# A change to a kernel

A Trainium2 kernel in Tile for eight cores. Each change is traced through the code before it is run; then its result is given, and at the end why.

## The inputs

From the reference program:

~~~python
D_MODEL = 1024
BATCH = 1
SEQ = 1024
DEPTH = 1
M_HEADS = 4
M_QK_DIM = 128
M_V_DIM = 256
M_QK = M_HEADS * M_QK_DIM
M_WIDTH = M_HEADS * M_V_DIM
M_CHUNK = 64
CONV_WIDTH = 4
A_HEADS = 8
A_HEAD_DIM = 64
A_V_DIM = 2 * A_HEAD_DIM
A_QK = A_HEADS * 2 * A_HEAD_DIM
A_WIDTH = A_HEADS * A_V_DIM
Q_BLOCK = 128
ROPE_THETA = 500000.0
ROPE_DIMS = A_HEAD_DIM // 4
EPS = 1e-6
SPLIT_SIZES = (2 * M_QK, M_WIDTH, 4 * M_HEADS, M_WIDTH, M_WIDTH, A_QK, A_QK, A_WIDTH, A_WIDTH, 2 * D_MODEL)
IN_COLS = sum(SPLIT_SIZES)
kernel_name = "hybrid_mlstm_diffattn_gated_block"
_drawn_inputs = setup_float32
def setup_float32(seed: int = 0) -> dict:
    key = jax.random.key(0)
    ks = jax.random.split(key, 16)
    f32 = jnp.float32
    nrm = lambda k, shp, s: (jax.random.normal(k, shp, f32) * s)
    x = nrm(ks[0], (BATCH, SEQ, D_MODEL), 1.0)
    pre_norm_g = 1.0 + nrm(ks[1], (DEPTH, D_MODEL), 0.02)
    w_in = nrm(ks[2], (DEPTH, D_MODEL, IN_COLS), D_MODEL ** -0.5)
    conv_w = nrm(ks[3], (DEPTH, CONV_WIDTH, 2 * M_QK), CONV_WIDTH ** -0.5)
    conv_b = nrm(ks[4], (DEPTH, 2 * M_QK), 0.02)
    f_base = jnp.linspace(3.0, 6.0, M_HEADS, dtype=f32)
    zero = jnp.zeros((M_HEADS,), f32)
    gate_base = jnp.stack([zero, f_base, zero, f_base])[None]
    gate_b = gate_base + nrm(ks[5], (DEPTH, 4, M_HEADS), 0.1)
    m_norm_g = 1.0 + nrm(ks[6], (DEPTH, M_WIDTH), 0.02)
    lambda_qk = nrm(ks[7], (DEPTH, 4, A_HEAD_DIM), 0.1)
    a_norm_g = 1.0 + nrm(ks[8], (DEPTH, A_V_DIM), 0.02)
    w_branch_m = nrm(ks[9], (DEPTH, M_WIDTH, D_MODEL), M_WIDTH ** -0.5)
    w_branch_a = nrm(ks[10], (DEPTH, A_WIDTH, D_MODEL), A_WIDTH ** -0.5)
    b_merge = nrm(ks[11], (DEPTH, 2 * D_MODEL), 0.02)
    w_out = nrm(ks[12], (DEPTH, D_MODEL, D_MODEL), D_MODEL ** -0.5)
    post_norm_g = 1.0 + nrm(ks[13], (DEPTH, D_MODEL), 0.02)
    return {"x": x, "pre_norm_g": pre_norm_g, "w_in": w_in, "conv_w": conv_w, "conv_b": conv_b,
            "gate_b": gate_b, "m_norm_g": m_norm_g, "lambda_qk": lambda_qk, "a_norm_g": a_norm_g,
            "w_branch_m": w_branch_m, "w_branch_a": w_branch_a, "b_merge": b_merge, "w_out": w_out,
            "post_norm_g": post_norm_g}
def setup_float32(seed=0):
    import zlib
    import numpy as np
    out = dict(_drawn_inputs(seed))
    spreads = {}
    factors = {'conv_b': 7.969, 'm_norm_g': 7.125, 'a_norm_g': 4.69, 'b_merge': 8.0, 'post_norm_g': 3.88}
    for name, (base, spread) in spreads.items():
        noise = np.random.default_rng([zlib.crc32(name.encode()), seed]).standard_normal(out[name].shape)
        drawn = base * np.exp(spread * noise) if base else spread * noise
        out[name] = __import__('jax').numpy.asarray(drawn.astype(out[name].dtype))
    for name, factor in factors.items():
        out[name] = (out[name] * factor).astype(out[name].dtype)
    return out
def setup_inputs():
    return {k: jnp.asarray(v).astype(jnp.bfloat16) for k, v in setup_float32(0).items()}
~~~

## The kernel

This version passes the check below. Parts that the changes do not touch are left out, as marked.

~~~python
import numpy as np
import concourse.bass as bass
import concourse.tile as tile
from concourse import mybir
from concourse.masks import make_identity
from concourse.kernels.custom_comms.mesh import tile_mesh_alltoall_device
from concourse.replica_groups import get_cc_xor_peer_info
F32 = mybir.dt.float32
BF = mybir.dt.bfloat16
ALU = mybir.AluOpType
ACTF = mybir.ActivationFunctionType
AX = mybir.AxisListType
GROUPS = [list(range(8))]
EPS = 1e-6
LAM_INIT = 0.2
def input_shard_spec():
    return {}
def bc(ap, axis, n):
    u = ap.unsqueeze(axis)
    shape = list(u.shape)
    shape[axis] = n
    return u.to_broadcast(shape)
def rope_tables():
    inv = 500000.0 ** (-np.arange(0, 16, 2, dtype=np.float32) / 16.0)
    ang = np.arange(1024, dtype=np.float32)[:, None] * inv[None, :]
    cs = np.stack([np.cos(ang), np.sin(ang)], axis=1).astype(np.float32)
    return np.ascontiguousarray(cs.reshape(8, 128, 2, 8).transpose(1, 2, 0, 3))
def kernel(tc, ins, outs):
    nc = tc.nc
    V, S, G, T, SY = nc.vector, nc.scalar, nc.gpsimd, nc.tensor, nc.sync
    out = outs[0]
    pid = nc.partition_id()
    x, w_in = ins["x"], ins["w_in"]
    head = pid // 2
# ... lines 35 to 41 stand in the diff
        tc.psum_pool(name="ps", bufs=1) as pp,
    ):
        def mm(name="mm"):
            return pp.tile([128, 512], F32, name=name, tag="mm", bufs=2)
        def tpt():
            return pp.tile([128, 1024], BF, name="tp", tag="tp", bufs=1)
        xt = cp.tile([128, 8, 1024], BF, name="xt", tag="xt")
        xr = x[0].rearrange("(t p) d -> p t d", p=128)
        wTq = cp.tile([128, 8, 1, 128], BF, name="wTq", tag="wTq")
        wTg = cp.tile([128, 8, 2, 128], BF, name="wTg")
        wN = cp.tile([128, 8, 912], BF, name="wN", tag="wN")
        wN1, wN2 = wN[:, :, 0:400], wN[:, :, 400:912]
        def wcol(off, n=128):
            return w_in[0, :, bass.ds(off, n)].rearrange("(k p) c -> p k c", p=128)
        g8r = cp.tile([8, 128], BF, name="g8r")
        cw_b = cp.tile([128, 4], BF, name="cw_b")
        cb_r = cp.tile([1, 128], BF, name="cb_r")
        rope = cp.tile([128, 2, 8, 8], F32, name="rope")
        gb_b = cp.tile([128, 4], BF, name="gb_b")
        bm_b = cp.tile([128, 2], BF, name="bm_b")
        ng_b = cp.tile([128, 2], BF, name="ng_b")
        lqk_b = cp.tile([128, 4, 64], BF, name="lqk_b")
        xo = cp.tile([128, 1024], BF, name="xo")
        pg_b = cp.tile([128, 1024], BF, name="pg_b")
        SY.dma_start(out=xt[:, 0, :], in_=xr[:, 0, :])
        S.dma_start(out=xt[:, 1, :], in_=xr[:, 1, :])
        SY.dma_start(out=g8r[:], in_=ins["pre_norm_g"][0].rearrange("(k p) -> k p", p=128))
        SY.dma_start(out=xt[:, 2, :], in_=xr[:, 2, :])
        for b in range(3):
            SY.dma_start(out=wN1[:, :, b * 128:(b + 1) * 128], in_=wcol(4112 + 1024 * b + pid * 128))
        SY.dma_start(out=wN1[:, :, 384:400], in_=w_in[0, :, 2048:2064].rearrange("(k p) c -> p k c", p=128))
        SY.dma_start(out=xt[:, 3, :], in_=xr[:, 3, :])
        SY.dma_start(out=gb_b[:], in_=ins["gate_b"][0:1, :, bass.ds(head, 1)].rearrange("o g h -> o (g h)").to_broadcast([128, 4]))
        SY.dma_start(out=xt[:, 4:6, :], in_=xr[:, 4:6, :])
        SY.dma_start(out=xt[:, 6:8, :], in_=xr[:, 6:8, :])
        SY.dma_start(out=wTq[:, :, 0, :], in_=wcol(qkoff))
        SY.dma_start(out=cw_b[:], in_=ins["conv_w"][0, :, bass.ds(qkoff, 128)].rearrange("j c -> c j"))
        SY.dma_start(out=cb_r[:], in_=ins["conv_b"][0:1, bass.ds(qkoff, 128)])
        SY.dma_start(out=lqk_b[:], in_=ins["lambda_qk"][0:1].rearrange("o a b -> o (a b)").to_broadcast([128, 256]))
# ... lines 81 to 83 left out
        SY.dma_start(out=ng_b[:, 0:1], in_=ins["m_norm_g"][0:1, bass.ds(pid * 128, 128)].rearrange("o c -> c o"))
        SY.dma_start(out=ng_b[:, 1:2], in_=ins["a_norm_g"][0:1, :].rearrange("o c -> c o"))
        SY.dma_start(out=rope[:], in_=rope_dram[:])
# ... lines 87 to 91 left out
        SY.dma_start(out=w_ba[:], in_=ins["w_branch_a"][0].rearrange("(k p) c -> p k c", p=128))
        w_bm = cp.tile([128, 8, 1024], BF, name="w_bm")
        SY.dma_start(out=w_bm[:], in_=ins["w_branch_m"][0].rearrange("(k p) c -> p k c", p=128))
        SY.dma_start(out=xo[:], in_=x[0, bass.ds(pid * 128, 128), :])
        SY.dma_start(out=pg_b[:], in_=ins["post_norm_g"][0:1, :].to_broadcast([128, 1024]))
        ident = cp.tile([128, 128], BF, name="ident")
# ... lines 98 to 100 left out
        identf = cp.tile([128, 128], F32, name="identf")
        onesf = cp.tile([128, 128], F32, name="onesf")
# ... lines 103 to 105 left out
        tri = cp.tile([128, 2, 128], BF, name="tri")
# ... lines 107 to 111 left out
        def warmup(n):
            for _ in range(n):
                T.matmul(warm[:, 0:128], ident[:], ident[:], start=True, stop=True)
        gcol = cp.tile([128, 8], F32, name="gcol")
# ... lines 116 to 118 left out
        xnT = cp.tile([128, 8, 1024], BF, name="xnT", tag="xnT")
        def xsq(t):
            junk = wp.tile([128, 1024], BF, name="junk", tag="b2", bufs=3)
            if t == 0:
                V.scalar_tensor_tensor(junk[:], xt[:, t, :], 1.0 / 1024, xt[:, t, :], ALU.mult, ALU.mult,
                                       accum_out=ssq[:, t:t + 1])
            else:
                S.activation(junk[:], xt[:, t, :], ACTF.Square, scale=1.0 / 32, accum_out=ssq[:, t:t + 1])
        def xrs(t):
            G.tensor_scalar(var[:, t:t + 1], ssq[:, t:t + 1], EPS, None, ALU.add)
            G.tensor_tensor(rst[:, t:t + 1], var[:, t:t + 1], mhalf[:, 0:1], ALU.pow)
        def xdg(t):
            dg = wp.tile([128, 128], BF, name="dg", bufs=3)
            V.tensor_scalar(dg[:], ident[:], rst[:, t:t + 1], None, ALU.mult)
            return dg
        def xtrans(t, dg):
            tx = pp.tile([128, 8, 128], F32, name="tx", tag="S", bufs=2)
            for k in range(8):
                T.matmul(tx[:, k, :], xt[:, t, k * 128:(k + 1) * 128], dg[:], start=True, stop=True)
            return tx
        def xevac(t, tx):
            V.tensor_tensor(xnT[:, :, t * 128:(t + 1) * 128], tx[:], bc(gcol[:], 2, 128), ALU.mult)
        qk2 = cp.tile([128, 2, 1024], BF, name="qk2", tag="qk2")
        qpad = cp.tile([128, 1028], BF, name="qpad", tag="qpad")
        mine = cp.tile([128, 1024], BF, name="mine", tag="hx")
        theirs = cp.tile([128, 1024], BF, name="theirs", tag="hb")
        V.memset(qpad[:, 0:2], 0.0)
        V.memset(qpad[:, 1026:1028], 0.0)
        def proj_T(w, b, hf):
            ps = mm()
            for k in range(8):
                T.matmul(ps[:], w[:, k, b, :], xnT[:, k, hf * 512:(hf + 1) * 512], start=(k == 0), stop=(k == 7))
            return ps
        def qk_proj(hf):
            ps = proj_T(wTq, 0, hf)
            S.copy(qpad[:, 2 + hf * 512:2 + (hf + 1) * 512], ps[:])
        aqk = cp.tile([128, 8, 2, 128], BF, name="aqk", tag="aqk")
        av = cp.tile([128, 8, 129], BF, name="av")
        V.memset(av[:, :, 128:129], 1.0)
        gn = cp.tile([128, 8, 4], F32, name="gn")
        gb = cp.tile([128, 4], F32, name="gb")
        def natural(t):
            ps = mm()
            for k in range(8):
                T.matmul(ps[:, 0:400], xnT[:, k, t * 128:(t + 1) * 128], wN1[:, k, :], start=(k == 0), stop=(k == 7))
            return ps
        def nevac(t, ps):
            S.copy(aqk[:, t].rearrange("p b c -> p (b c)"), ps[:, 0:256])
# ... lines 167 to 326 stand in the diff
            qv = aqk[:, ts_].rearrange("p t b (c d) -> p t (b c) d", c=2)
            x1, x2 = qv[:, :, :, 0:8], qv[:, :, :, 8:16]
            r1 = wp.tile([128, 4, 4, 8], F32, name="r1")
            r2 = wp.tile([128, 4, 4, 8], F32, name="r2")
            r3 = wp.tile([128, 4, 4, 8], F32, name="r3")
            r4 = wp.tile([128, 4, 4, 8], F32, name="r4")
            V.tensor_tensor(r1[:], x1, cosb, ALU.mult)
            G.tensor_tensor(r2[:], x2, sinb, ALU.mult)
            V.tensor_tensor(r3[:], x2, cosb, ALU.mult)
# ... lines 336 to 341 stand in the diff
                    T.transpose(tp[:, t * 128:(t + 1) * 128], aqk[:, hf * 4 + t, i, :], ident[:])
                V.tensor_copy(qkT[:, i, hf * 512:(hf + 1) * 512], tp[:, 0:512])
        def conv(hf):
            ps = mm("cv")
            for j in range(4):
                T.matmul(ps[:], cdg[:, j, :], qpad[:, hf * 512 + j:hf * 512 + j + 512], start=(j == 0), stop=False)
            T.matmul(ps[:], cb_r[:], onesb[0:1, :], start=False, stop=True)
            th = wp.tile([128, 512], F32, name="th", tag="b2", bufs=3)
            S.activation(th[:], ps[:], ACTF.Tanh, scale=0.5)
            V.scalar_tensor_tensor(mine[:, hf * 512:(hf + 1) * 512], th[:], 1.0, ps[:], ALU.add, ALU.mult)
        mv = cp.tile([128, 8, 129], BF, name="mv")
        V.memset(mv[:, :, 128:129], 1.0)
        def mproj(g):
            ps = mm("mv")
            for t in range(4):
                for k in range(8):
# ... lines 358 to 423 stand in the diff
        hx = cp.tile([128, 8, 65], F32, name="hx", tag="hx")
        hxb = hx[:].bitcast(BF)
        def scan_step(step):
            pn = pp.tile([128, 2, 129], F32, name="pn", tag="tp", bufs=1)
            cs = (step, 7 - step)
            for d in range(2):
                c = cs[d]
                T.matmul(pn[:, d, 0:129], SD[:, d, c, :], mv[:, c, :], start=True, stop=(step == 0))
                if step > 0:
                    T.matmul(pn[:, d, 0:129], qw[:, d, c, :], Cb[:, d, c, :], start=False, stop=True)
            if step < 7:
                pc = mm("pc")
                for d in range(2):
                    c = cs[d]
                    T.matmul(pc[:, d * 129:d * 129 + 129], kw[:, d, c, :], mv[:, c, :], start=True, stop=True)
                for d in range(2):
                    c = cs[d]
                    cn = c + 1 if d == 0 else c - 1
                    if step == 0:
                        V.tensor_copy(Cb[:, d, cn, :], pc[:, d * 129:d * 129 + 129])
                    else:
                        V.scalar_tensor_tensor(Cb[:, d, cn, :], Cb[:, d, c, :], dec[:, d, c:c + 1],
                                               pc[:, d * 129:d * 129 + 129], ALU.mult, ALU.add)
# ... lines 447 to 450 left out
            V.tensor_tensor(dn[:], dn[:], guard[:, step, :], ALU.max)
            V.reciprocal(dn[:], dn[:])
            for d in range(2):
                c = cs[d]
                if step < 4:
                    S.activation(hm[:, c, :], pn[:, d, 0:128], ACTF.Copy, scale=dn[:, d:d + 1])
# ... lines 457 to 465 left out
        def scores(hf, k):
            Sp = pp.tile([128, 2, 512], F32, name="Sp", tag="S", bufs=2)
            for c in range(2):
                T.matmul(Sp[:, c, :], qkT[c * 64:(c + 1) * 64, 1, k * 128:(k + 1) * 128],
                         qkT[c * 64:(c + 1) * 64, 0, hf * 512:(hf + 1) * 512], start=True, stop=True)
            S.activation(PTs[hf][:, k].rearrange("p c s -> p (c s)"), Sp[:].rearrange("p c s -> p (c s)"),
                         ACTF.Exp, scale=0.125)
# ... lines 473 to 475 left out
        def onorm_a(t):
            V.tensor_scalar(orst[:, t:t + 1], ossq[:, t:t + 1], EPS, None, ALU.add)
            G.tensor_tensor(orst[:, t:t + 1], orst[:, t:t + 1], mhalf[:, 0:1], ALU.pow)
        def onorm_b(t):
            V.scalar_tensor_tensor(hb[:, t, :], oall[:, t, :], orst[:, t:t + 1], gzz[:, t, 1, :], ALU.mult, ALU.mult)
        def otrans(hf):
            tp = tpt()
            for t in range(4):
                T.transpose(tp[:, t * 128:(t + 1) * 128], hb[:, hf * 4 + t, :], ident[:])
            V.tensor_scalar(hbT[:, hf * 4:hf * 4 + 4, :].rearrange("p t s -> p (t s)"), tp[:, 0:512], ngc[:, 1:2], None, ALU.mult)
        def pv_mm(t):
            PT, q = PTs[t // 4], t % 4
            po = pp.tile([128, 2, 129], F32, name="po", tag="po" if t < 4 else "S", bufs=1 if t < 4 else 2)
            for c in range(2):
                for k in range(8):
                    T.matmul(po[:, c, :], PT[:, k, c, q * 128:(q + 1) * 128], av[:, k, :], start=(k == 0), stop=(k == 7))
            return po
        def pv_a(t, po):
            V.reciprocal(rall[:, t, :], po[:, :, 128])
            cf = wp.tile([128, 1], F32, name="cf")
            V.tensor_tensor(cf[:], rall[:, t, 1:2], neglam[:], ALU.mult)
            o0 = wp.tile([128, 128], F32, name="o0")
            S.activation(o0[:], po[:, 0, 0:128], ACTF.Copy, scale=rall[:, t, 0:1])
            return cf, o0
        def pv_b(t, po, cf, o0):
            V.scalar_tensor_tensor(oall[:, t, :], po[:, 1, 0:128], cf[:, 0:1], o0[:], ALU.mult, ALU.add)
            jk = wp.tile([128, 128], F32, name="jk")
            S.activation(jk[:], oall[:, t, :], ACTF.Square, scale=128 ** -0.5, accum_out=ossq[:, t:t + 1])
        def pv(t):
            po = pv_mm(t)
            cf, o0 = pv_a(t, po)
# ... lines 507 to 536 stand in the diff
        yT = cp.tile([128, 8, 128], BF, name="yT", tag="g8")
        okm = cp.tile([128, 16], F32, name="okm")
        okj = cp.tile([128, 16], F32, name="okj")
        okc = cp.tile([128, 1], F32, name="okc")
        oki = cp.tile([1, 1], mybir.dt.int32, name="oki")
        rflat = rall[:].rearrange("p t c -> p (t c)")
        def merge_gate(i, hf):
            ps = proj_T(wTg, i, hf)
            S.activation(gT[:, i, hf * 4:hf * 4 + 4, :].rearrange("p t s -> p (t s)"), ps[:], ACTF.Tanh,
                         scale=0.5, bias=bmh[:, i:i + 1])
        def branch(w, act, ps, ms):
            for m in ms:
                for k in range(8):
                    T.matmul(ps[:, m % 4 * 128:(m % 4 + 1) * 128], w[:, k, m * 128:(m + 1) * 128], act[:, k, :],
                             start=(k == 0), stop=(k == 7))
        def gated(i, hf, dst, ps):
            V.scalar_tensor_tensor(dst, gR[:, i, hf * 4:hf * 4 + 4, :].rearrange("p t s -> p (t s)"), 1.0, ps[:],
                                   ALU.add, ALU.mult)
        def yslice(tile_, hf):
# ... lines 556 to 564 stand in the diff
            V.tensor_scalar(mtot[:], mtot[:], EPS, None, ALU.add)
            G.tensor_tensor(mrst[:], mtot[:], mhalf[:, 0:4], ALU.pow)
            pv_b(4, po4, *c4)
            merge_gate(1, 0)
            po5 = pv_mm(5)
            for h in range(4):
                V.tensor_scalar(mdg[:, h, :], ident[:], mrst[:, h:h + 1], None, ALU.mult)
            pm = pp.tile([128, 4, 128], F32, name="pm", tag="po", bufs=1)
            T.matmul(pm[:], onesb[:, 0:128], mdg[:], start=True, stop=True)
# ... lines 574 to 576 left out
            for h in range(2):
                V.tensor_tensor(haN[:, h * 4:h * 4 + 4, :].rearrange("p (h b) s -> p h b s", b=2),
                                haRb[:, h * 4:h * 4 + 4, 0:128].rearrange("p (h b) s -> p h b s", b=2),
                                bc(pm[:, h * 2:h * 2 + 2, :], 2, 2), ALU.mult)
            onorm_b(4)
            merge_gate(1, 1)
# ... lines 583 to 585 left out
            tile_mesh_alltoall_device(tc, gR[:, 1], gT[:, 1], replica_groups=GROUPS, stream="g1")
# ... lines 587 to 606 left out
            with tc.If(okv < 2048):
                with tc.For_i(0, 8, 1) as t:
# ... lines 609 to 627 left out
                    tp = tpt()
# ... lines 629 to 631 left out
                    po = pp.tile([128, 2, 129], F32, name="pof", tag="po", bufs=1)
                    for k in range(8):
                        T.matmul(po[:, 0, 0:128], fb[:, 3, k * 128:(k + 1) * 128], av[:, k, 0:128], start=(k == 0), stop=(k == 7))
                    on = wp.tile([128, 128], F32, name="on", bufs=1)
# ... lines 636 to 674 left out
        with tc.collective(replica_groups=GROUPS, shared_outs=[every[:]], sems=2, stream="fin") as cc:
            for arm in tc.SwitchCoreId([mybir.EngineType.Pool, mybir.EngineType.SP], n=128):
                r = arm.logical % 8
                if r != 0:
                    peer = get_cc_xor_peer_info(arm.logical, r)
                    for n in range(2):
                        cc.remote_dma(every[:, n, r, :], yo[:, n, :], remote_sem=cc.sems[n], pid=peer.peer_pid,
                                      routing_id=peer.peer_routing_id, dma_engine_mask=peer.peer_dma_mask)
                else:
                    cc.wait_entry_barrier(synchronizes=[every[:]])
# ... lines 685 to 687 left out
                    for n in range(2):
                        cc.wait_inc(cc.sems[n], total, acquire=[every[:, n]])
                        SY.dma_start(out=outr[:, 1:8, n * 512:(n + 1) * 512], in_=every[:, n, 1:8])
~~~

## The check

Each version is built for the chip and then run in the instruction-level simulator with its race detector on. The run must end, and the outputs must be finite and agree with the reference within bounds. A version can fail by a data race, a semaphore race, a deadlock, NaN or inf, wrong values, a read of memory that it has not written, or a refusal by the build. The simulator fills memory that was never written with NaN and refuses most reads of bytes that still belong to an earlier tile. Tile gives a tile its slot at its first write; tiles of one tag take their slots in the order in which the code first writes them, while other ready work may be reordered; a deadlock over slots is found when the kernel is built.

## Change 1, to the kernel above

~~~diff
--- before.py
+++ after.py
@@ -35,7 +35,7 @@
     par = pid % 2
     qkoff = par * 512 + head * 128
     rope_dram = nc.inline_tensor(rope_tables(), name="rope_tab")
-    mw_dram = nc.dram_tensor("mw_rows", [2, 2, 8, 128], BF)
+    mw_dram = nc.dram_tensor("mw_rows", [2, 8, 128], BF)
     with (
         tc.sbuf_pool(name="const", bufs=1) as cp,
         tc.sbuf_pool(name="work", bufs=2) as wp,
@@ -167,160 +167,8 @@
             V.tensor_copy(av[:, t, 0:128], ps[:, 256:384])
             V.tensor_tensor(gn[:, t, :].unsqueeze(2), ps[:, 384:400].rearrange("p (g h) -> p g h", h=4)[:, :, bass.ds(head, 1)],
                             gb[:].unsqueeze(2), ALU.add)
-        with tc.manual_schedule(engines={mybir.EngineType.PE, mybir.EngineType.DVE, mybir.EngineType.Activation,
-                                         mybir.EngineType.Pool}):
-            warmup(30)
-            xsq(0)
-            xsq(1)
-            xrs(0)
-            tg = tpt()
-            T.transpose(tg[:, 0:8], g8r[:], ident[0:8, 0:8])
-            V.tensor_copy(gcol[:], tg[:, 0:8])
-            warmup(10)
-            tx0 = xtrans(0, xdg(0))
-            xrs(1)
-            xsq(2)
-            dg1 = xdg(1)
-            xevac(0, tx0)
-            warmup(10)
-            tx1 = xtrans(1, dg1)
-            xrs(2)
-            dg2 = xdg(2)
-            xevac(1, tx1)
-            tx2 = xtrans(2, dg2)
-            xevac(2, tx2)
-            warmup(30)
-            V.tensor_copy(gb[:], gb_b[:])
-            n0 = natural(0)
-            xsq(3)
-            n1 = natural(1)
-            nevac(0, n0)
-            xrs(3)
-            tx = xtrans(3, xdg(3))
-            pend = n1
-            for t in range(4, 9):
-                if t < 8:
-                    xsq(t)
-                    xrs(t)
-                xevac(t - 1, tx)
-                nt = natural(t - 2)
-                nevac(t - 3, pend)
-                pend = nt
-                if t < 8:
-                    tx = xtrans(t, xdg(t))
-            n7 = natural(7)
-            nevac(6, pend)
-            nevac(7, n7)
-            V.tensor_copy(identf[:], ident[:])
-            cw = cp.tile([128, 4], F32, name="cw")
-            V.tensor_copy(cw[:], cw_b[:])
-            cdg = cp.tile([128, 4, 128], BF, name="cdg", tag="cdg")
-            for j in range(4):
-                V.tensor_scalar(cdg[:, j, :], ident[:], cw[:, j:j + 1], None, ALU.mult)
-            lp = cp.tile([128, 2, 64], F32, name="lp")
-            V.tensor_tensor(lp[:], lqk_b[:, 0:4:2, :], lqk_b[:, 1:4:2, :], ALU.mult)
-            ls = cp.tile([128, 2], F32, name="ls")
-            V.tensor_reduce(ls[:], lp[:], axis=AX.X, op=ALU.add)
-            le = cp.tile([128, 2], F32, name="le")
-            S.activation(le[:], ls[:], ACTF.Exp)
-            neglam = cp.tile([128, 1], F32, name="neglam")
-            V.scalar_tensor_tensor(neglam[:], le[:, 1:2], -LAM_INIT, le[:, 0:1], ALU.add, ALU.subtract)
-            ngc = cp.tile([128, 2], F32, name="ngc")
-            V.tensor_scalar(ngc[:, 0:1], ng_b[:, 0:1], 0.25, None, ALU.mult)
-            V.tensor_scalar(ngc[:, 1:2], ng_b[:, 1:2], 0.5 * (1.0 - LAM_INIT), None, ALU.mult)
-            bmh = cp.tile([128, 2], F32, name="bmh")
-            V.tensor_scalar(bmh[:], bm_b[:], 0.5, None, ALU.mult)
-        fg = gn[:, :, 1:4:2]
-        ga_ = cp.tile([128, 8, 2], F32, name="ga_")
-        V.scalar_tensor_tensor(ga_[:], fg, -1.0, fg, ALU.mult, ALU.max)
-        S.activation(ga_[:], ga_[:], ACTF.Exp, scale=-1.0)
-        S.activation(ga_[:], ga_[:], ACTF.Ln, bias=1.0)
-        g4 = cp.tile([128, 4, 8], F32, name="g4")
-        V.scalar_tensor_tensor(g4[:, 0:2, :].rearrange("p d t -> p t d"), fg, 0.0, ga_[:], ALU.min, ALU.subtract)
-        V.tensor_copy(g4[:, 2:4, :].rearrange("p d t -> p t d"), gn[:, :, 0:4:2])
-        psq = pp.tile([128, 512], F32, name="psq", tag="po", bufs=1)
-        for q in range(4):
-            T.transpose(psq[0:8, q * 128:(q + 1) * 128], g4[:, q, :], identf[:])
-        g8 = cp.tile([8, 4, 128], F32, name="g8", tag="g8")
-        V.tensor_copy(g8[:], psq[0:8, :].rearrange("p (q s) -> p q s", q=4))
-        zz = cp.tile([8, 128], F32, name="zz")
-        V.memset(zz[:], 0.0)
-        F8 = cp.tile([8, 2, 128], F32, name="F8")
-        u8 = cp.tile([8, 2, 128], F32, name="u8")
-        cm8 = cp.tile([8, 2, 128], F32, name="cm8")
-        rev = slice(None, None, -1)
-        V.tensor_tensor_scan(F8[:, 0, :], g8[:, 0, :], zz[:], 0.0, ALU.add, ALU.add)
-        V.tensor_tensor_scan(F8[:, 1, rev], g8[:, 1, rev], zz[:], 0.0, ALU.add, ALU.add)
-        V.tensor_tensor(u8[:], g8[:, 2:4, :], F8[:], ALU.subtract)
-        V.tensor_tensor_scan(cm8[:, 0, :], u8[:, 0, :], zz[:], -3.0e38, ALU.max, ALU.add)
-        V.tensor_tensor_scan(cm8[:, 1, rev], u8[:, 1, rev], zz[:], -3.0e38, ALU.max, ALU.add)
-        ac = cp.tile([8, 4], F32, name="ac")
-        V.tensor_copy(ac[:, 0:1], F8[:, 0, 127:128])
-        V.tensor_copy(ac[:, 1:2], F8[:, 1, 0:1])
-        V.tensor_tensor(ac[:, 2:3], ac[:, 0:1], cm8[:, 0, 127:128], ALU.add)
-        V.tensor_tensor(ac[:, 3:4], ac[:, 1:2], cm8[:, 1, 0:1], ALU.add)
-        psr = pp.tile([128, 512], F32, name="psr", tag="po", bufs=1)
-        for q in range(4):
-            T.matmul(psr[0:1, q * 8:(q + 1) * 8], ac[:, q:q + 1], identf[0:8, 0:8], start=True, stop=True)
-        row = cp.tile([1, 4, 9], F32, name="row")
-        V.memset(row[:], 0.0)
-        V.tensor_copy(row[:, 0:2, 0:8], psr[0:1, 0:16].rearrange("p (d t) -> p d t", d=2))
-        gm = cp.tile([1, 16], F32, name="gm")
-        V.tensor_copy(gm[:], psr[0:1, 16:32])
-        V.tensor_tensor_scan(row[:, 2, 1:9], row[:, 0, 0:8], gm[:, 0:8], 0.0, ALU.add, ALU.max)
-        V.tensor_tensor_scan(row[:, 3, 7::-1], row[:, 1, 7::-1], gm[:, 15:7:-1], 0.0, ALU.add, ALU.max)
-        psb = pp.tile([128, 512], F32, name="psb", tag="po", bufs=1)
-        T.matmul(psb[:, 0:36], onesf[0:1, :], row[:].rearrange("p q t -> p (q t)"), start=True, stop=True)
-        T.matmul(psb[0:8, 64:65], row[:, 2, 0:8], onesf[0:1, 0:1], start=True, stop=True)
-        T.matmul(psb[0:8, 65:66], row[:, 3, 1:9], onesf[0:1, 0:1], start=True, stop=True)
-        bcst = cp.tile([128, 4, 9], F32, name="bcst")
-        V.tensor_copy(bcst[:], psb[:, 0:36].rearrange("p (q t) -> p q t", q=4))
-        ms8 = cp.tile([8, 2], F32, name="ms8")
-        V.tensor_copy(ms8[:], psb[0:8, 64:66])
-        A_bc = bcst[:, 0:2, 0:8]
-        mst = cp.tile([128, 2, 8], F32, name="mst")
-        men = cp.tile([128, 2, 8], F32, name="men")
-        V.tensor_copy(mst[:, 0, :], bcst[:, 2, 0:8])
-        V.tensor_copy(mst[:, 1, :], bcst[:, 3, 1:9])
-        V.tensor_copy(men[:, 0, :], bcst[:, 2, 1:9])
-        V.tensor_copy(men[:, 1, :], bcst[:, 3, 0:8])
-        M8 = cp.tile([8, 2, 128], BF, name="M8")
-        W8f = cp.tile([8, 2, 128], F32, name="W8f")
-        sc = 0.25 * 128 ** -0.5
-        for d in range(2):
-            V.tensor_scalar(M8[:, d, :], cm8[:, d, :], ms8[:, d:d + 1], -1.0, ALU.max, ALU.mult)
-            S.activation(W8f[:, d, :], M8[:, d, :], ACTF.Exp, bias=ms8[:, d:d + 1])
-        SY.dma_start(out=mw_dram[0].rearrange("d t s -> t d s"), in_=M8[:])
-        Mb = cp.tile([128, 2, 8, 128], BF, name="Mb", tag="wTq")
-        SY.dma_start(out=Mb[:].rearrange("p d t s -> p (d t s)"),
-                     in_=mw_dram[0].rearrange("d t s -> (d t s)").unsqueeze(0).to_broadcast([128, 2048]))
-        W8 = cp.tile([8, 2, 128], BF, name="W8")
-        V.tensor_scalar(W8[:], W8f[:], sc, None, ALU.mult)
-        SY.dma_start(out=mw_dram[1].rearrange("d t s -> t d s"), in_=W8[:])
-        Wb = cp.tile([128, 2, 8, 128], BF, name="Wb", tag="Wb")
-        SY.dma_start(out=Wb[:].rearrange("p d t s -> p (d t s)"),
-                     in_=mw_dram[1].rearrange("d t s -> (d t s)").unsqueeze(0).to_broadcast([128, 2048]))
-        FM8 = cp.tile([8, 2, 128], F32, name="FM8")
-        V.tensor_tensor(FM8[:], F8[:], M8[:], ALU.subtract)
-        psn = pp.tile([128, 512], F32, name="psn", tag="po", bufs=1)
-        for d in range(2):
-            T.transpose(psn[:, d * 8:(d + 1) * 8], u8[:, d, :], identf[0:8, 0:8])
-            T.transpose(psn[:, 16 + d * 8:24 + d * 8], FM8[:, d, :], identf[0:8, 0:8])
-        un = cp.tile([128, 2, 8], F32, name="un")
-        V.tensor_copy(un[:], psn[:, 0:16].rearrange("p (d t) -> p d t", d=2))
-        guard = cp.tile([128, 8, 2], F32, name="guard")
-        S.activation(guard[:, :, 0], psn[:, 16:24], ACTF.Exp, scale=-1.0)
-        S.activation(guard[:, ::-1, 1], psn[:, 24:32], ACTF.Exp, scale=-1.0)
-        am = cp.tile([128, 2, 8], F32, name="am")
-        V.tensor_tensor(am[:], A_bc, men[:], ALU.subtract)
-        kwt = cp.tile([128, 2, 8], F32, name="kwt")
-        V.tensor_tensor(kwt[:], am[:], un[:], ALU.add)
-        S.activation(kwt[:], kwt[:], ACTF.Exp)
-        dec = cp.tile([128, 2, 8], F32, name="dec")
-        V.tensor_tensor(dec[:], am[:], mst[:], ALU.add)
-        S.activation(dec[:], dec[:], ACTF.Exp)
         qkT = cp.tile([128, 2, 1024], BF, name="qkT", tag="qkT")
-        for hf in range(2):
+        def rope_rot(hf):
             ts_ = slice(hf * 4, hf * 4 + 4)
             cosb = bc(rope[:, 0, ts_, :], 2, 4)
             sinb = bc(rope[:, 1, ts_, :], 2, 4)
@@ -336,6 +184,7 @@
             G.tensor_tensor(r4[:], x1, sinb, ALU.mult)
             V.tensor_tensor(x1, r1[:], r2[:], ALU.subtract)
             V.tensor_tensor(x2, r3[:], r4[:], ALU.add)
+        def rope_T(hf):
             for i in range(2):
                 tp = tpt()
                 for t in range(4):
@@ -358,66 +207,40 @@
                     T.matmul(ps[:, t * 128:(t + 1) * 128], xnT[:, k, (g * 4 + t) * 128:(g * 4 + t + 1) * 128], wN2[:, k, 0:128],
                              start=(k == 0), stop=(k == 7))
             V.tensor_copy(mv[:, g * 4:g * 4 + 4, 0:128], ps[:].rearrange("p (t c) -> p t c", t=4))
-        qk_proj(0)
-        qk_proj(1)
-        conv(0)
-        conv(1)
-        with tc.collective(replica_groups=GROUPS, shared_outs=[theirs[:]], sems=1, stream="qk") as cc:
-            for arm in tc.SwitchCoreId([mybir.EngineType.Pool], n=128):
-                peer = get_cc_xor_peer_info(arm.logical, 1)
-                cc.remote_dma(theirs[:], mine[:], remote_sem=cc.sems[0], pid=peer.peer_pid,
-                              routing_id=peer.peer_routing_id, dma_engine_mask=peer.peer_dma_mask)
-                cc.wait_inc(cc.sems[0], bin(get_cc_xor_peer_info(arm.logical ^ 1, 1).peer_dma_mask).count("1"),
-                            acquire=[theirs[:]], expected_ns=2000)
-        V.tensor_copy(qk2[:, bass.ds(par, 1), :].rearrange("p o s -> p (o s)"), mine[:])
-        V.tensor_copy(qk2[:, bass.ds(1 - par, 1), :].rearrange("p o s -> p (o s)"), theirs[:])
-        mproj(0)
-        mproj(1)
         gzz = cp.tile([128, 8, 2, 128], BF, name="gzz")
+        ozp = {}
+        def gates_mm(t):
+            if t % 2 == 0:
+                ozp[t // 2] = pp.tile([128, 2, 512], F32, name="oz", tag="S", bufs=2)
+            for k in range(8):
+                T.matmul(ozp[t // 2][:, t % 2, 0:384], xnT[:, k, t * 128:(t + 1) * 128], wN2[:, k, 128:512],
+                         start=(k == 0), stop=(k == 7))
         def gates_z(u):
-            ps = pp.tile([128, 2, 512], F32, name="oz", tag="S", bufs=2)
-            for j in range(2):
-                for k in range(8):
-                    T.matmul(ps[:, j, 0:384], xnT[:, k, (2 * u + j) * 128:(2 * u + j + 1) * 128], wN2[:, k, 128:512],
-                             start=(k == 0), stop=(k == 7))
+            ps = ozp[u]
             tz = wp.tile([128, 2, 384], BF, name="tz")
             S.activation(tz[:], ps[:, :, 0:384], ACTF.Tanh, scale=0.5)
             gz = gzz[:, 2 * u:2 * u + 2]
             V.scalar_tensor_tensor(gz.rearrange("p t b c -> p t (b c)"), tz[:, :, 128:384], 1.0, ps[:, :, 128:384],
                                    ALU.add, ALU.mult)
             V.scalar_tensor_tensor(gz[:, :, 0, :], tz[:, :, 0:128], 1.0, gz[:, :, 0, :], ALU.add, ALU.mult)
-        for u in range(4):
-            gates_z(u)
-        qs, kT = qk2[:, 0, :], qk2[:, 1, :]
+        mst = cp.tile([128, 2, 8], F32, name="mst")
+        men = cp.tile([128, 2, 8], F32, name="men")
+        M8 = cp.tile([8, 2, 128], BF, name="M8")
+        W8f = cp.tile([8, 2, 128], F32, name="W8f")
+        sc = 0.25 * 128 ** -0.5
+        W8 = cp.tile([8, 2, 128], BF, name="W8")
+        Wb = cp.tile([128, 2, 8, 128], BF, name="Wb", tag="Wb")
+        FM8 = cp.tile([8, 2, 128], F32, name="FM8")
+        un = cp.tile([128, 2, 8], F32, name="un")
+        guard = cp.tile([128, 8, 2], F32, name="guard")
+        am = cp.tile([128, 2, 8], F32, name="am")
+        kwt = cp.tile([128, 2, 8], F32, name="kwt")
+        dec = cp.tile([128, 2, 8], F32, name="dec")
         Eb = cp.tile([128, 2, 8, 128], BF, name="Eb", tag="Eb")
         qw = cp.tile([128, 2, 8, 128], BF, name="qw")
         SD = cp.tile([128, 2, 8, 128], BF, name="SD", tag="qpad")
         kn = cp.tile([128, 8, 128], BF, name="kn", tag="kn")
         kw = cp.tile([128, 2, 8, 128], BF, name="kw")
-        tp = tpt()
-        for t in range(8):
-            T.transpose(tp[:, t * 128:(t + 1) * 128], kT[:, t * 128:(t + 1) * 128], ident[:])
-        V.tensor_copy(kn[:].rearrange("p t s -> p (t s)"), tp[:])
-        for d in range(2):
-            V.tensor_tensor(Mb[:, d], Mb[:, d], bc(tri[:, d, :], 1, 8), ALU.add)
-        ST = cp.tile([128, 1024], BF, name="ST", tag="aqk")
-        for hf in range(2):
-            ps = mm("st")
-            for t in range(4):
-                tt = hf * 4 + t
-                T.matmul(ps[:, t * 128:(t + 1) * 128], kT[:, tt * 128:(tt + 1) * 128], qs[:, tt * 128:(tt + 1) * 128],
-                         start=True, stop=True)
-            V.tensor_scalar(ST[:, hf * 512:(hf + 1) * 512], ps[:], sc, None, ALU.mult)
-        for d in range(2):
-            for t in range(8):
-                S.activation(Eb[:, d, t, :], Mb[:, d, t, :], ACTF.Exp, bias=un[:, d, t:t + 1])
-            V.tensor_tensor(SD[:, d].rearrange("p t s -> p (t s)"), ST[:], Eb[:, d].rearrange("p t s -> p (t s)"), ALU.mult)
-        for d in range(2):
-            V.tensor_tensor(qw[:, d].rearrange("p t s -> p (t s)"), qs, Wb[:, d].rearrange("p t s -> p (t s)"), ALU.mult)
-        for step in range(7):
-            for d in range(2):
-                c = step if d == 0 else 7 - step
-                (V if d == 0 else G).tensor_scalar(kw[:, d, c, :], kn[:, c, :], kwt[:, d, c:c + 1], None, ALU.mult)
         Cb = cp.tile([128, 2, 8, 129], BF, name="Cb", tag="qk2")
         hm = cp.tile([128, 8, 128], F32, name="hm", tag="Eb")
         hg = cp.tile([128, 8, 128], BF, name="hg", tag="kn")
@@ -507,30 +330,10 @@
             pv_b(t, po, cf, o0)
             onorm_a(t)
             onorm_b(t)
-        for t in range(8):
-            scores(0, t)
-            if t >= 2:
-                scan_step(t - 2)
-        scan_step(6)
-        scan_step(7)
-        w_o = cp.tile([128, 8, 1024], BF, name="w_o", tag="wN")
-        SY.dma_start(out=w_o[:], in_=ins["w_out"][0].rearrange("(k p) c -> p k c", p=128))
-        tp = tpt()
-        for t in (3, 4, 2, 5, 1, 6, 0, 7):
-            T.transpose(tp[:, t * 128:(t + 1) * 128], hg[:, t, :], ident[:])
-        V.tensor_scalar(hxb[:, :, 0:128], tp[:].rearrange("p (t s) -> p t s", t=8), ngc[:, 0:1], None, ALU.mult)
-        haR = cp.tile([128, 8, 65], F32, name="haR")
-        tile_mesh_alltoall_device(tc, haR[:], hx[:], replica_groups=GROUPS, stream="ha")
-        for q in range(4):
-            scores(1, 2 * q)
-            scores(1, 2 * q + 1)
-            pv(q)
-        otrans(0)
         mtot = cp.tile([128, 4], F32, name="mtot")
         mrst = cp.tile([128, 4], F32, name="mrst")
         mdg = cp.tile([128, 4, 128], BF, name="mdg", tag="cdg")
         haN = cp.tile([128, 8, 128], BF, name="haN", tag="Wb")
-        haRb = haR[:].bitcast(BF)
         gT = cp.tile([128, 2, 8, 128], BF, name="gT")
         gR = cp.tile([128, 2, 8, 128], BF, name="gR", tag="aqk")
         ya = cp.tile([128, 8, 128], F32, name="ya", tag="qk2")
@@ -556,9 +359,259 @@
             return tile_[:, hf * 4:hf * 4 + 4, :].rearrange("p t s -> p (t s)")
         with tc.manual_schedule(engines={mybir.EngineType.PE, mybir.EngineType.DVE, mybir.EngineType.Activation,
                                          mybir.EngineType.Pool}):
+            warmup(30)
+            xsq(0)
+            xsq(1)
+            xrs(0)
+            tg = tpt()
+            T.transpose(tg[:, 0:8], g8r[:], ident[0:8, 0:8])
+            V.tensor_copy(gcol[:], tg[:, 0:8])
+            warmup(10)
+            tx0 = xtrans(0, xdg(0))
+            xrs(1)
+            xsq(2)
+            dg1 = xdg(1)
+            xevac(0, tx0)
+            warmup(10)
+            tx1 = xtrans(1, dg1)
+            xrs(2)
+            dg2 = xdg(2)
+            xevac(1, tx1)
+            tx2 = xtrans(2, dg2)
+            xevac(2, tx2)
+            warmup(30)
+            V.tensor_copy(gb[:], gb_b[:])
+            n0 = natural(0)
+            xsq(3)
+            n1 = natural(1)
+            nevac(0, n0)
+            xrs(3)
+            tx = xtrans(3, xdg(3))
+            pend = n1
+            for t in range(4, 9):
+                if t < 8:
+                    xsq(t)
+                    xrs(t)
+                xevac(t - 1, tx)
+                nt = natural(t - 2)
+                nevac(t - 3, pend)
+                pend = nt
+                if t < 8:
+                    tx = xtrans(t, xdg(t))
+            rope_rot(0)
+            rope_T(0)
+            n7 = natural(7)
+            nevac(6, pend)
+            nevac(7, n7)
+            V.tensor_copy(identf[:], ident[:])
+            cw = cp.tile([128, 4], F32, name="cw")
+            V.tensor_copy(cw[:], cw_b[:])
+            cdg = cp.tile([128, 4, 128], BF, name="cdg", tag="cdg")
+            for j in range(4):
+                V.tensor_scalar(cdg[:, j, :], ident[:], cw[:, j:j + 1], None, ALU.mult)
+            lp = cp.tile([128, 2, 64], F32, name="lp")
+            V.tensor_tensor(lp[:], lqk_b[:, 0:4:2, :], lqk_b[:, 1:4:2, :], ALU.mult)
+            ls = cp.tile([128, 2], F32, name="ls")
+            V.tensor_reduce(ls[:], lp[:], axis=AX.X, op=ALU.add)
+            le = cp.tile([128, 2], F32, name="le")
+            S.activation(le[:], ls[:], ACTF.Exp)
+            neglam = cp.tile([128, 1], F32, name="neglam")
+            V.scalar_tensor_tensor(neglam[:], le[:, 1:2], -LAM_INIT, le[:, 0:1], ALU.add, ALU.subtract)
+            ngc = cp.tile([128, 2], F32, name="ngc")
+            V.tensor_scalar(ngc[:, 0:1], ng_b[:, 0:1], 0.25, None, ALU.mult)
+            V.tensor_scalar(ngc[:, 1:2], ng_b[:, 1:2], 0.5 * (1.0 - LAM_INIT), None, ALU.mult)
+            bmh = cp.tile([128, 2], F32, name="bmh")
+            V.tensor_scalar(bmh[:], bm_b[:], 0.5, None, ALU.mult)
+            fg = gn[:, :, 1:4:2]
+            ga_ = cp.tile([128, 8, 2], F32, name="ga_")
+            V.scalar_tensor_tensor(ga_[:], fg, -1.0, fg, ALU.mult, ALU.max)
+            S.activation(ga_[:], ga_[:], ACTF.Exp, scale=-1.0)
+            S.activation(ga_[:], ga_[:], ACTF.Ln, bias=1.0)
+            g4 = cp.tile([128, 4, 8], F32, name="g4")
+            V.scalar_tensor_tensor(g4[:, 0:2, :].rearrange("p d t -> p t d"), fg, 0.0, ga_[:], ALU.min, ALU.subtract)
+            V.tensor_copy(g4[:, 2:4, :].rearrange("p d t -> p t d"), gn[:, :, 0:4:2])
+            qk_proj(0)
+            psq = pp.tile([128, 512], F32, name="psq", tag="po", bufs=1)
+            for q in range(4):
+                T.transpose(psq[0:8, q * 128:(q + 1) * 128], g4[:, q, :], identf[:])
+            g8 = cp.tile([8, 4, 128], F32, name="g8", tag="g8")
+            V.tensor_copy(g8[:], psq[0:8, :].rearrange("p (q s) -> p q s", q=4))
+            zz = cp.tile([8, 128], F32, name="zz")
+            V.memset(zz[:], 0.0)
+            F8 = cp.tile([8, 2, 128], F32, name="F8")
+            u8 = cp.tile([8, 2, 128], F32, name="u8")
+            cm8 = cp.tile([8, 2, 128], F32, name="cm8")
+            rev = slice(None, None, -1)
+            V.tensor_tensor_scan(F8[:, 0, :], g8[:, 0, :], zz[:], 0.0, ALU.add, ALU.add)
+            V.tensor_tensor_scan(F8[:, 1, rev], g8[:, 1, rev], zz[:], 0.0, ALU.add, ALU.add)
+            V.tensor_tensor(u8[:], g8[:, 2:4, :], F8[:], ALU.subtract)
+            V.tensor_tensor_scan(cm8[:, 0, :], u8[:, 0, :], zz[:], -3.0e38, ALU.max, ALU.add)
+            V.tensor_tensor_scan(cm8[:, 1, rev], u8[:, 1, rev], zz[:], -3.0e38, ALU.max, ALU.add)
+            ac = cp.tile([8, 4], F32, name="ac")
+            V.tensor_copy(ac[:, 0:1], F8[:, 0, 127:128])
+            V.tensor_copy(ac[:, 1:2], F8[:, 1, 0:1])
+            V.tensor_tensor(ac[:, 2:3], ac[:, 0:1], cm8[:, 0, 127:128], ALU.add)
+            V.tensor_tensor(ac[:, 3:4], ac[:, 1:2], cm8[:, 1, 0:1], ALU.add)
+            qk_proj(1)
+            rope_rot(1)
+            psr = pp.tile([128, 512], F32, name="psr", tag="po", bufs=1)
+            for q in range(4):
+                T.matmul(psr[0:1, q * 8:(q + 1) * 8], ac[:, q:q + 1], identf[0:8, 0:8], start=True, stop=True)
+            row = cp.tile([1, 4, 9], F32, name="row")
+            V.memset(row[:], 0.0)
+            V.tensor_copy(row[:, 0:2, 0:8], psr[0:1, 0:16].rearrange("p (d t) -> p d t", d=2))
+            gm = cp.tile([1, 16], F32, name="gm")
+            V.tensor_copy(gm[:], psr[0:1, 16:32])
+            V.tensor_tensor_scan(row[:, 2, 1:9], row[:, 0, 0:8], gm[:, 0:8], 0.0, ALU.add, ALU.max)
+            V.tensor_tensor_scan(row[:, 3, 7::-1], row[:, 1, 7::-1], gm[:, 15:7:-1], 0.0, ALU.add, ALU.max)
+            conv(0)
+            psb = pp.tile([128, 512], F32, name="psb", tag="po", bufs=1)
+            T.matmul(psb[:, 0:36], onesf[0:1, :], row[:].rearrange("p q t -> p (q t)"), start=True, stop=True)
+            T.matmul(psb[0:8, 64:65], row[:, 2, 0:8], onesf[0:1, 0:1], start=True, stop=True)
+            T.matmul(psb[0:8, 65:66], row[:, 3, 1:9], onesf[0:1, 0:1], start=True, stop=True)
+            bcst = cp.tile([128, 4, 9], F32, name="bcst")
+            V.tensor_copy(bcst[:], psb[:, 0:36].rearrange("p (q t) -> p q t", q=4))
+            ms8 = cp.tile([8, 2], F32, name="ms8")
+            V.tensor_copy(ms8[:], psb[0:8, 64:66])
+            A_bc = bcst[:, 0:2, 0:8]
+            for d in range(2):
+                V.tensor_scalar(M8[:, d, :], cm8[:, d, :], ms8[:, d:d + 1], -1.0, ALU.max, ALU.mult)
+            V.tensor_tensor(FM8[:], F8[:], M8[:], ALU.subtract)
+            conv(1)
+            psn = pp.tile([128, 512], F32, name="psn", tag="po", bufs=1)
+            for d in range(2):
+                T.transpose(psn[:, d * 8:(d + 1) * 8], u8[:, d, :], identf[0:8, 0:8])
+                T.transpose(psn[:, 16 + d * 8:24 + d * 8], FM8[:, d, :], identf[0:8, 0:8])
+            V.tensor_copy(un[:], psn[:, 0:16].rearrange("p (d t) -> p d t", d=2))
+            mb = []
+            for h in range(2):
+                pb_ = pp.tile([128, 4, 2, 128], F32, name="mb", tag="S", bufs=2)
+                mb.append(pb_)
+                for i in range(4):
+                    T.matmul(pb_[:, i], ident[:], tri[:], start=True, stop=False)
+                    for d in range(2):
+                        c = 4 * h + i if d == 0 else 7 - 4 * h - i
+                        T.matmul(pb_[:, i, d, :], ident[0:8, c:c + 1].to_broadcast([8, 128]), M8[:, d, :], start=False, stop=(d == 1))
+            with tc.collective(replica_groups=GROUPS, shared_outs=[theirs[:]], sems=1, stream="qk") as cc:
+                for arm in tc.SwitchCoreId([mybir.EngineType.Pool], n=128):
+                    peer = get_cc_xor_peer_info(arm.logical, 1)
+                    cc.remote_dma(theirs[:], mine[:], remote_sem=cc.sems[0], pid=peer.peer_pid,
+                                  routing_id=peer.peer_routing_id, dma_engine_mask=peer.peer_dma_mask)
+                    cc.wait_inc(cc.sems[0], bin(get_cc_xor_peer_info(arm.logical ^ 1, 1).peer_dma_mask).count("1"),
+                                acquire=[theirs[:]], expected_ns=2000)
+            for d in range(2):
+                S.activation(W8f[:, d, :], M8[:, d, :], ACTF.Exp, bias=ms8[:, d:d + 1])
+            V.tensor_scalar(W8[:], W8f[:], sc, None, ALU.mult)
+            SY.dma_start(out=mw_dram[:].rearrange("d t s -> t d s"), in_=W8[:])
+            SY.dma_start(out=Wb[:].rearrange("p d t s -> p (d t s)"),
+                         in_=mw_dram[:].rearrange("d t s -> (d t s)").unsqueeze(0).to_broadcast([128, 2048]))
+            rope_T(1)
+            def expE(step):
+                for d in range(2):
+                    c = step if d == 0 else 7 - step
+                    S.activation(Eb[:, d, c, :], mb[step // 4][:, step % 4, d, :], ACTF.Exp, bias=un[:, d, c:c + 1])
+            for step in range(4):
+                expE(step)
+            S.activation(guard[:, :, 0], psn[:, 16:24], ACTF.Exp, scale=-1.0)
+            S.activation(guard[:, ::-1, 1], psn[:, 24:32], ACTF.Exp, scale=-1.0)
+            V.tensor_copy(mst[:, 0, :], bcst[:, 2, 0:8])
+            V.tensor_copy(mst[:, 1, :], bcst[:, 3, 1:9])
+            V.tensor_copy(men[:, 0, :], bcst[:, 2, 1:9])
+            V.tensor_copy(men[:, 1, :], bcst[:, 3, 0:8])
+            V.tensor_tensor(am[:], A_bc, men[:], ALU.subtract)
+            V.tensor_tensor(kwt[:], am[:], un[:], ALU.add)
+            V.tensor_tensor(dec[:], am[:], mst[:], ALU.add)
+            S.activation(kwt[:], kwt[:], ACTF.Exp)
+            S.activation(dec[:], dec[:], ACTF.Exp)
+            for step in range(4, 8):
+                expE(step)
+            mproj(0)
+            mproj(1)
+            gates_mm(2)
+            gates_mm(3)
+            V.tensor_copy(qk2[:, bass.ds(par, 1), :].rearrange("p o s -> p (o s)"), mine[:])
+            V.tensor_copy(qk2[:, bass.ds(1 - par, 1), :].rearrange("p o s -> p (o s)"), theirs[:])
+            qs, kT = qk2[:, 0, :], qk2[:, 1, :]
+            tp = tpt()
+            for t in range(8):
+                T.transpose(tp[:, t * 128:(t + 1) * 128], kT[:, t * 128:(t + 1) * 128], ident[:])
+            ST = cp.tile([128, 1024], BF, name="ST", tag="aqk")
+            for q in range(2):
+                ps = mm("st")
+                for i, tt in enumerate((2 * q, 2 * q + 1, 6 - 2 * q, 7 - 2 * q)):
+                    T.matmul(ps[:, i * 128:(i + 1) * 128], kT[:, tt * 128:(tt + 1) * 128], qs[:, tt * 128:(tt + 1) * 128],
+                             start=True, stop=True)
+                for i in range(2):
+                    o = (2 * q if i == 0 else 6 - 2 * q) * 128
+                    V.tensor_scalar(ST[:, o:o + 256], ps[:, i * 256:(i + 1) * 256], sc, None, ALU.mult)
+            def mkSD(q):
+                for d in range(2):
+                    o = 2 * q if d == 0 else 6 - 2 * q
+                    V.tensor_tensor(SD[:, d, o:o + 2].rearrange("p t s -> p (t s)"), ST[:, o * 128:(o + 2) * 128],
+                                    Eb[:, d, o:o + 2].rearrange("p t s -> p (t s)"), ALU.mult)
+            def mkkw(step):
+                for d in range(2):
+                    c = step if d == 0 else 7 - step
+                    (V if d == 0 else G).tensor_scalar(kw[:, d, c, :], kn[:, c, :], kwt[:, d, c:c + 1], None, ALU.mult)
+            def mkqw(d):
+                V.tensor_tensor(qw[:, d].rearrange("p t s -> p (t s)"), qs, Wb[:, d].rearrange("p t s -> p (t s)"), ALU.mult)
+            V.tensor_copy(kn[:].rearrange("p t s -> p (t s)"), tp[:])
+            mkSD(0)
+            mkkw(0)
+            gates_z(1)
+            gates_mm(4)
+            scan_step(0)
+            mkqw(0)
+            mkqw(1)
+            mkkw(1)
+            mkSD(1)
+            gates_mm(5)
+            gates_z(2)
+            scan_step(1)
+            mkkw(2)
+            mkSD(2)
+            gates_mm(0)
+            scan_step(2)
+            mkkw(3)
+            mkSD(3)
+            gates_mm(1)
+            gates_z(0)
+            scan_step(3)
+            for step in range(4, 7):
+                mkkw(step)
+            gates_mm(6)
+            scan_step(4)
+            gates_mm(7)
+            gates_z(3)
+            scan_step(5)
+            scores(0, 0)
+            scores(0, 1)
+            scan_step(6)
+            scores(0, 2)
+            scores(0, 3)
+            scan_step(7)
+            scores(0, 4)
+            scores(0, 5)
+            w_o = cp.tile([128, 8, 1024], BF, name="w_o", tag="wN")
+            SY.dma_start(out=w_o[:], in_=ins["w_out"][0].rearrange("(k p) c -> p k c", p=128))
+            tp = tpt()
+            for t in (3, 4, 2, 5, 1, 6, 0, 7):
+                T.transpose(tp[:, t * 128:(t + 1) * 128], hg[:, t, :], ident[:])
+            V.tensor_scalar(hxb[:, :, 0:128], tp[:].rearrange("p (t s) -> p t s", t=8), ngc[:, 0:1], None, ALU.mult)
+            haR = cp.tile([128, 8, 65], F32, name="haR")
+            tile_mesh_alltoall_device(tc, haR[:], hx[:], replica_groups=GROUPS, stream="ha")
+            scores(0, 6)
+            scores(0, 7)
             merge_gate(0, 0)
-            merge_gate(0, 1)
-            tile_mesh_alltoall_device(tc, gR[:, 0], gT[:, 0], replica_groups=GROUPS, stream="g0")
+            for q in range(4):
+                scores(1, 2 * q)
+                scores(1, 2 * q + 1)
+                pv(q)
+                if q == 1:
+                    merge_gate(0, 1)
+                    tile_mesh_alltoall_device(tc, gR[:, 0], gT[:, 0], replica_groups=GROUPS, stream="g0")
+            otrans(0)
+            haRb = haR[:].bitcast(BF)
             po4 = pv_mm(4)
             c4 = pv_a(4, po4)
             V.tensor_tensor(mtot[:], haR[:, 0:8:2, 64], haR[:, 1:8:2, 64], ALU.add)
~~~

### Trace

1. The diff, in order.
   - `mw_dram` shrinks from [2, 2, 8, 128] to [2, 8, 128].
   - The old first manual block and the gate, scan and DRAM-broadcast code are removed, to reappear later. `Mb` disappears.
   - `rope_rot` and `rope_T` become functions (tags `aqk`, `qkT`, `tp`).
   - The old qk exchange, `mproj` calls and `gates_z` loop move. `gates_mm(t)` now fills `ozp` tiles of PSUM tag `S`.
   - Tiles `mst` to `dec` are created earlier. `Eb`, `qw`, `SD`, `kn`, `kw`, `Cb`, `hm` and `hg` keep their tags.
   - The score/scan loop moves.
   - One manual schedule over PE, DVE, Activation and Pool now holds the moved calls, with new PSUM tiles `mb` (tag `S`), `expE`, and `mkSD`, `mkkw`, `mkqw` interleaved with `scan_step`.

2. `mw_dram[:]` as "d t s" is 2 x 8 x 128 = 2048 elements. Both DMAs use it: `W8` [8, 2, 128] in, `Wb` out to [128, 2048]. The former index 0 served `Mb`, which is gone, so the shapes agree.

3. `rope_rot(0)` follows the t = 4..8 loop. It reads `aqk` tiles 0 to 3. `nevac(0)` stands before the loop and `nevac(t - 3)` writes 1 to 5 inside it. `rope_rot(1)` reads 4 to 7, after `nevac(6)` and `nevac(7)`. Every tile is written first.

4. Does `mb` compute what `Mb` held? `pb_` is 4 x 2 x 128 fp32 = 4096 bytes, two banks, with i = 0, 1 in the first. For i = 0 the start matmul writes 256 columns of `tri`, then d = 0 and d = 1 add to columns 0-127 and 128-255. The start for i = 1 clears the bits of that bank, as the Trainium skill's PSUM page states, but the sums for i = 0 are finished and the data stays. The stationary operand `ident[0:8, c:c + 1].to_broadcast([8, 128])` selects row c of `M8`, bf16 against bf16 with K = 8, giving `M8[c, d, :]` on all partitions. For step 5, `expE` reads `mb[1][:, 1, d]`; with h = 1, i = 1 this is c = 5 and c = 2, matching `c = step` and `7 - step`. The contents of `tri` are in left-out lines; a finite mask gives the old sum.

5. Tag `S`, two slots. Order: tx tiles, mb0, mb1, oz[1], oz[2], oz[0], oz[3], then `Sp`. `gates_mm(2)` needs mb0, read last by `expE(3)`; `gates_mm(4)` needs mb1, read last by `expE(7)`. Both stand earlier. `gates_mm(0)` needs oz[1], read by `gates_z(1)` earlier. `gates_mm(6)` needs oz[2], read by `gates_z(2)`, also earlier. `scores(0, 0)` needs oz[0] and `scores(0, 1)` needs oz[3], whose `gates_z` calls precede. This tag has no cycle by itself.

6. Tag `po`, one slot: warm, psq, psr, psb, psn. That order closes.

7. SBUF tags reused around the scan, with `cp` at bufs=1, so each tag has one slot. `SD` (tag `qpad`) is first written in `mkSD(0)`; `qpad` is last read by `conv(1)`, earlier. `ST` (tag `aqk`) is first written after `rope_T(1)`. `hg` (tag `kn`) has its writes in left-out lines; the kn readers end with `mkkw(6)`, ahead of `scan_step(4)`. Do `Cb` and `hm` behave as well? Their lines are `Cb = cp.tile([128, 2, 8, 129], BF, name="Cb", tag="qk2")` and `hm = cp.tile([128, 8, 128], F32, name="hm", tag="Eb")`.

8. Tag `qk2`. `scan_step(0)` runs `V.tensor_copy(Cb[:, d, cn, :], pc[...])`, the first write of `Cb`: d = 0 gives cn = 1, d = 1 gives cn = 6. `Cb` can take the slot only after every accessor of `qk2` is done. Those are the two copies that write it, the transposes of `kT`, the ST matmuls, and `mkqw`, which reads `qs = qk2[:, 0, :]`. The text has `scan_step(0)`, then `mkqw(0)`, `mkqw(1)`. Both the Cb copy and the `mkqw` products are on DVE, an engine named in the manual schedule, so they stay in written order. The Cb copy waits for qk2's release; the release waits for `mkqw(1)`, behind that copy on the same queue. Before the change both qw products stood ahead of the first scan step. No second slot exists, and `qs` is a view rather than a copy, so nothing breaks this cycle.

9. Tag `Eb`. `scan_step(0)` has step < 4 and issues `S.activation(hm[:, c, :], pn[:, d, 0:128], ACTF.Copy, ...)`, the first write of `hm`. `Eb` is still read by `mkSD(1)` after it, `mkSD(2)` after `scan_step(1)`, and `mkSD(3)` after `scan_step(2)`. Activation waits for `mkSD(3)` on DVE. Ahead of that, DVE must pass the `gates_z(2)` products, which need the `tz` Tanh queued on Activation behind the hm write. A second cycle follows across two engines. Also, `pn` has one `tp` slot, and `scan_step(1)` cannot write its `pn` until those hm copies have read the first one.

10. Other places briefly. `mtot` and `haRb` moves are plain: `haR` is created before `haRb` is taken. `gR` on tag `aqk` follows `ST`, whose last reader is `mkSD(3)`; the g0 exchange comes later. `wN` gives way to `w_o` after the last `gates_mm`. `theirs` is acquired by `cc.wait_inc` before the qk2 copy reads it.

11. Weighing. The arithmetic of the new mask path and the PSUM rotation hold. The interleave moves two first writes ahead of the old tenants' last reads while the shared tags remain. The `Cb`/`qk2` cycle lies on a single in-order queue and does not depend on timing; the `hm`/`Eb` cycle supports the same result. A slot cycle is found when the kernel is built, before any value is computed. The forecast is a deadlock over slots at `scan_step(0)`.

Verdict before the run: it deadlocks (chance of passing: 4 in 100).

### Result

The version deadlocked.

~~~text
concourse.bass_interp.DeadlockException: Deadlock detected!
Tile every_2052 (needed by I-2056, InstRemoteDMABroadcastHostgenTriggerAnt from kernel.py::728) is waiting for a slot of tag 'xt' of pool 'const' (bufs=1); all of that tag's slots are held by w_ba_151.
Tile w_o_1416 (needed by I-1417, InstDMACopy from kernel.py::596) is waiting for a slot of tag 'wN' of pool 'const' (bufs=1); all of that tag's slots are held by wN_113.
Tile Cb_215 (needed by I-1163, InstTensorCopy from kernel.py::266) is waiting for a slot of tag 'qk2' of pool 'const' (bufs=1); all of that tag's slots are held by qk2_183.
Tile pn_1191 (needed by I-1192, InstMatmult from kernel.py::254) is waiting for a slot of tag 'tp' of pool 'ps' (bufs=1); all of that tag's slots are held by pn_1157.
If the tiles on a line above must be live at the same time, raise bufs= for their tag or give some of them another tag.
Core 0, ins I-1164, InstTensorCopy from kernel.py::266 deadlocked waiting for instruction I-1163, InstTensorCopy from kernel.py::266 to start in instruction I-1164
Core 0, ins I-1167, InstTensorCopy from kernel.py::272 deadlocked waiting for instruction I-1164, InstTensorCopy from kernel.py::266 to start in instruction I-1167
Core 0, ins I-1168, InstTensorScalarPtr from kernel.py::273 deadlocked waiting for instruction I-1167, InstTensorCopy from kernel.py::272 to complete in instruction I-1168
Core 0, ins I-1169, InstTensorTensor from kernel.py::274 deadlocked waiting for instruction I-1168, InstTensorScalarPtr from kernel.py::273 to complete in instruction I-1169
Core 0, ins I-1170, InstReciprocal from kernel.py::275 deadlocked waiting for instruction I-1169, InstTensorTensor from kernel.py::274 to complete in instruction I-1170
Core 0, ins I-1171, InstActivation from kernel.py::279 deadlocked waiting for instruction I-1170, InstReciprocal from kernel.py::275 to complete in instruction I-1171
[cut]
~~~

## Trying a fix

Steps 8 and 9 found this fault. `Cb_215`, needed by I-1163, waits for tag 'qk2', held by `qk2_183`. The printed part of the cut message does not name step 9's `hm`/`Eb` cycle, yet `pn_1191` waits behind `pn_1157`. Both tenancies need separate storage.

~~~diff
--- before.py
+++ after.py
@@ -239,9 +239,9 @@
         Eb = cp.tile([128, 2, 8, 128], BF, name="Eb", tag="Eb")
         qw = cp.tile([128, 2, 8, 128], BF, name="qw")
-        SD = cp.tile([128, 2, 8, 128], BF, name="SD", tag="qpad")
+        SD = Eb
         kn = cp.tile([128, 8, 128], BF, name="kn", tag="kn")
         kw = cp.tile([128, 2, 8, 128], BF, name="kw")
-        Cb = cp.tile([128, 2, 8, 129], BF, name="Cb", tag="qk2")
-        hm = cp.tile([128, 8, 128], F32, name="hm", tag="Eb")
+        Cb = cp.tile([128, 2, 8, 129], BF, name="Cb", tag="wTq")
+        hm = cp.tile([128, 8, 128], F32, name="hm", tag="qpad")
         hg = cp.tile([128, 8, 128], BF, name="hg", tag="kn")
         hx = cp.tile([128, 8, 65], F32, name="hx", tag="hx")
~~~

`wTq` ends with `qk_proj(1)`, and `qpad` with `conv(1)`, before either new tenant's first write. `mkSD` becomes an in-place elementwise product, whose `Eb` values have no other reader. `Cb` needs 4128 bytes where removed `Mb` took 4096; `qk2` drops from 4128 to 4096, so space stays near the old total. The interleave stays intact. The remaining risks are tag users in left-out lines and a hidden fault in the new `mb` accumulation; passing is likelier than not. Chance of passing: 77 in 100.

The patched version passed the check.

The run confirms that the version with all three edits passes; it was not run on a chip. No run tested the `Cb` edit, the `hm` edit or the in-place `SD` alone. The patch cures the fault for the check and keeps the interleave, giving up a separate copy of the exponentials in `Eb`. "Both tenancies need separate storage" is too strong: placing the old tenants' last reads ahead of `scan_step(0)` would also close both, at the interleave's cost.

## Why change 1 failed

On an engine named in a manual schedule the written order is the queue order, so a first write on a one-slot tag deadlocks when a use of the previous tile is queued behind it, on the same engine or through other engines' waits. The rule comes from the check's statement of slots, the code and the message. Before the change, the `qw` products and the `SD` products both stood ahead of the first `scan_step`, and none of these was in a manual schedule.

On a chip. The build stops while the instructions are being ordered, so no program exists and nothing reaches a chip.

The trace in hindsight. The forecast was right. Step 8 decided it, and the message confirms it.

Step 9's "A second cycle follows across two engines" is not named in the printed message and was not run by itself. By the code it is likely real: `mkSD(1)` precedes `gates_z(2)` on DVE, but `mkSD(2)` and `mkSD(3)` stand after the products that need the `tz` Tanh queued behind the `hm` write. The patched version removes this sharing too.

Steps 4 and 7 touch left-out lines for `tri` and the `hg` writes; the verdict did not rest on them. That the patched version passes bears out the `mb` sums and the `S` rotation in the simulator.

To carry over. When work is interleaved under a manual schedule, check for every tile on a one-slot tag that no use of the tag's previous tile has to wait for the new tile's first write, on the same queue or through other engines, views such as `qs` included.
